# A change to a kernel

A Trainium2 kernel in Tile. Each change is traced through the code before it is run; then its result is given, and at the end why.

## The inputs

From the reference program:

~~~python
D_MODEL = 1024
BATCH = 1
SEQ = 256
DEPTH = 2
CHUNK = 64
Q_BLOCK = 128
ROPE_THETA = 500000.0
HEAD_DIM = 64
MLA_HEADS = 8
DIFF_HEADS = 4
FOX_HEADS = 4
D_MIX = (MLA_HEADS + DIFF_HEADS + FOX_HEADS) * HEAD_DIM
MLA_Q_RANK = 384
MLA_KV_RANK = 256
MLA_NOPE = 64
MLA_ROPE = 32
MLA_V = HEAD_DIM
DIFF_QK = HEAD_DIM // 2
DIFF_V = HEAD_DIM
DIFF_ROT = DIFF_QK // 4
DIFF_W = DIFF_HEADS * HEAD_DIM
FOX_W = FOX_HEADS * HEAD_DIM
IN_SPLITS = (MLA_Q_RANK, MLA_KV_RANK, MLA_ROPE,
             DIFF_W, DIFF_W, DIFF_W,
             FOX_W, FOX_W, FOX_W, FOX_HEADS)
IN_COLS = MLA_Q_RANK + MLA_KV_RANK + MLA_ROPE + 3 * DIFF_W + 3 * FOX_W + FOX_HEADS
N_EXPERTS = 16
N_GROUPS = 4
GROUP_SIZE = N_EXPERTS // N_GROUPS
TOP_K = 2
D_EXPERT = 512
DEEPNORM_ALPHA = (2 * DEPTH) ** 0.25
DEEPNORM_BETA = (8 * DEPTH) ** -0.25
LN_EPS = 1e-5
RMS_EPS = 1e-6
NEG_INF = -1e30
F32 = jnp.float32
DEPTH_2 = 1
QBLK = 128
EPS = 1e-6
REC_HEADS = 4
REC_DK = 128
REC_DV = 128
ATT_HEADS = 8
def setup_inputs(seed=0):
    out = dict(first_inputs(seed))
    for name, value in second_inputs(seed + 1).items():
        if name != "x":
            out[name + "_2"] = value
    return out
def setup_inputs(seed=0):
    import zlib
    import numpy as np
    out = dict(_drawn_inputs(seed))
    spreads = {}
    factors = {'mla_q_norm_g': 8.0,
     'mla_kv_norm_g': 3.451,
     'diff_lam_k1': 3.684,
     'diff_subln_g': 2.792,
     'norm1_g_2': 3.137,
     'norm2_g_2': 5.682,
     'lb_logits_2': 6.311,
     'rec_out_g_2': 8.0,
     'q_norm_g_2': 8.0,
     'k_norm_g_2': 8.0,
     'idx_k_norm_g_2': 3.944,
     'idx_k_norm_b_2': 5.08,
     'attn_out_g_2': 8.0,
     'b_rg_2': 6.687,
     'b_re_2': 8.0}
    for name, (base, spread) in spreads.items():
        noise = np.random.default_rng([zlib.crc32(name.encode()), seed]).standard_normal(out[name].shape)
        drawn = base * np.exp(spread * noise) if base else spread * noise
        out[name] = jnp.asarray(drawn.astype(out[name].dtype))
    for name, factor in factors.items():
        out[name] = (out[name] * factor).astype(out[name].dtype)
    return out
~~~

## The kernel

This version passes the check below. Parts that the changes do not touch are left out, as marked.

~~~python
import math
from contextlib import ExitStack
import numpy as np
import concourse.bass as bass
import concourse.tile as tile
from concourse import mybir
from concourse._compat import with_exitstack
F32 = mybir.dt.float32
F32R = mybir.dt.float32r
BF = mybir.dt.bfloat16
I32 = mybir.dt.int32
U8 = mybir.dt.uint8
# ... lines 13 to 17 left out
D = 1024
P = 128
# ... lines 20 to 30 left out
LATE = (3, 21), (3, 20)
# ... lines 32 to 34 left out
MOE_SEQ = ("wwwqwwwwwwrryxrbwwwwbbwwwwwwwwwrrrbwwwwbbwwwwwwwwwrrrbwwwwbbwwwwwwwwwrrrbwwwwbbwwwwwwwwwwwwwwwwr",
# ... lines 36 to 38 left out
ADA_MX, ADA_TR = ((0, 1, 2, 3), (4, 6, 7, 8, 9), (11,)), (5, 10)
LEVELS = (1, 2, 4, 8, 16, 32, 64)
HALVES = (slice(0, P), slice(P, 3 * P))
class Net:
# ... lines 43 to 45 left out
    def __init__(self, ctx, tc, A, out, dbg=None, stop=None):
# ... lines 47 to 49 left out
        self.cp = en(tc.tile_pool(name="cp", bufs=1))
        self.wp = en(tc.tile_pool(name="wp", bufs=self.NW))
        self.rp = en(tc.tile_pool(name="rp", bufs=self.NR))
        self.bp = en(tc.tile_pool(name="bp", bufs=self.NB))
        self.mp = en(tc.tile_pool(name="mp", bufs=2))
        self.sp = en(tc.tile_pool(name="sp", bufs=2))
# ... lines 56 to 60 left out
    def ps(self, name, tag):
        return self.pp.tile([P, 512], F32, name=name, tag=tag)
    def big(self, shape, name, dt=F32):
        return self.bp.tile(shape, dt, name=name, tag="b")
# ... lines 65 to 94 left out
    def evac(self, out, in_, scale=None, bias=None, eng=None):
        nc = self.nc
        if eng is None:
            eng = "av"[self.flip % 2]
            self.flip += 1
        if eng == "a":
            if bias is not None:
                nc.scalar.activation(out, in_, AF.Identity, bias=bias, scale=1.0 if scale is None else scale)
            else:
                nc.scalar.activation(out, in_, AF.Copy, scale=1.0 if scale is None else scale)
        else:
            if scale is None and bias is None:
                nc.vector.tensor_copy(out, in_)
            elif bias is None:
                nc.vector.tensor_scalar(out, in_, scale, None, op0=ALU.mult)
            else:
                nc.vector.tensor_scalar(out, in_, scale, bias, op0=ALU.mult, op1=ALU.add)
    def loads(self):
# ... lines 113 to 151 left out
    def consts2(self):
        nc, A, cp, c = self.nc, self.A, self.cp, self.c
        ident = c["ident"]
# ... lines 155 to 199 left out
    def lambdas(self):
        nc, c, cp, sp = self.nc, self.c, self.cp, self.sp
# ... lines 202 to 214 left out
    def ln_scale(self, st, eng):
        nc, sp = self.nc, self.sp
# ... lines 217 to 234 left out
    def to_T(self, xn, hT, g, b, i, tag="t"):
        nc = self.nc
        for k4 in range(2):
            pt = self.ps("pt", tag)
            for k in range(4):
                nc.tensor.transpose(pt[:, k * P:(k + 1) * P], xn[:, 4 * k4 + k, :], self.c["ident"])
# ... lines 241 to 244 left out
    def ln_in(self):
        c = self.c
        xn = self.big([P, 2, 8, P], "xn")
        hT = self.big([P, 8, S], "hT")
# ... lines 249 to 270 left out
    def proj(self, ps, w, hT, c0, m, nk=8):
# ... lines 272 to 304 left out
    def proj3(self, n, parts, outs, eng=None, tok=False):
# ... lines 306 to 320 left out
    def tok3(self, n, parts, outs, eng=None):
        yield from self.proj3(n, parts, [(ps, i * P, P, first) for ps, i, first in outs], eng, True)
    def spill(self, hT, i, scale, name, eng=None, tag="t"):
# ... lines 324 to 333 left out
    def rope(self, src, tab, npart, half, scale):
        nc = self.nc
        C, Sg = self.c["C" + tab], self.c["S" + tab]
        if half == 16:
            mask = [(i + 16) % 32 for i in range(32)]
        else:
            mask = [i + 4 if i < 4 else (i - 4 if i < 8 else i) for i in range(32)]
# ... lines 341 to 356 left out
    def softmax(self, sc, E):
        nc, sp = self.nc, self.sp
# ... lines 359 to 373 left out
            nc.tensor.transpose(t[:, j * P:(j + 1) * P], E[:, j * P:(j + 1) * P], self.c["ident"])
# ... lines 375 to 398 left out
    def units(self, nheads, q, k, mask, v, finish, soft=None, norm=None):
        st = {}
        def mk(g):
            def fS():
                ps = self.ps("s", "s")
                self.scores(ps, q(g), k(g), mask)
# ... lines 405 to 432 left out
    def to_tok(self, hT, x, i, scale, eng=None, tag="t"):
        v = x.rearrange("t (q k) -> t k q", k=8)
        for k4 in range(2):
            pt = self.ps("pxt", tag)
            for k in range(4):
                self.nc.tensor.transpose(pt[:, k * P:(k + 1) * P], hT[:, 4 * k4 + k, i * P:(i + 1) * P],
                                         self.c["ident"])
            self.evac(v[:, 4 * k4:4 * k4 + 4, :], pt.rearrange("t (k q) -> t k q", k=4), scale, eng=eng)
# ... lines 441 to 444 left out
    def mixer_loads(self, l):
        pw = self.A["p_w_in"][l]
        W = {}
# ... lines 448 to 456 left out
        for n, src, shape in order:
            W[n] = self.wload(src, shape, "w_" + n)
        W["ada"] = self.ada_loads(ADA_MX[l][:ADA_1[l]])
        W["wo"] = self.out_loads(self.A["p_w_out"][l], OUT[0][0], OUT[0][1])
        return W
# ... lines 462 to 469 left out
    def mixer(self, l, hT, parts, W, ada, mid, tr, load):
# ... lines 471 to 485 left out
        for j in range(2):
            self.proj(pc[j][:, :S], W["w0"], hT, j * P, P)
# ... lines 488 to 496 left out
        xd = [self.spill(hT, i, ALPHA, f"xd{l}") for i in range(2)]
# ... lines 498 to 501 left out
        for _ in self.proj3("w1", parts, [(pc[j][:, :S], j * P, P, True) for j in range(2)]):
# ... lines 503 to 508 left out
        for _ in self.proj3("w2", parts, [(pk[0:36, :S], 128, 36, True), (pc[:, :S], 0, P, True)]):
# ... lines 510 to 519 left out
        def diff_qk(n, dst, sc):
            pd = self.ps("pd", "a")
            yield from self.proj3(n, parts, [(pd[:, j * S:(j + 1) * S], j * P, P, j == 0) for j in range(2)])
# ... lines 523 to 526 left out
        def tok(n, dst):
            pv = self.ps("ptok", "a")
            yield from self.tok3(n, parts, [(pv[:, i * S:(i + 1) * S], i, i == 0) for i in range(2)])
            self.evac(dst.rearrange("p i f -> p (i f)"), pv)
            yield
        fox = {}
        def fox_cum():
            QKf = fox["QKf"] = self.big([P, 2, 4, S], "QKf")
            pcu = self.ps("pcu", "a")
            for h in range(4):
                nc.tensor.matmul(pcu[32 * h:32 * h + 32, :S], c["ident"][r4, 32 + h:33 + h].to_broadcast([4, 32]), ffs[r4],
# ... lines 538 to 541 left out
            for h in range(4):
                q = slice(h * 32, (h + 1) * 32)
                nc.gpsimd.tensor_scalar(QKf[64:96, 0, h, :], cum[q], au[q, 0:1], au[q, 1:2], op0=ALU.mult, op1=ALU.add)
                nc.gpsimd.tensor_scalar(QKf[64:96, 1, h, :], cum[q], au[q, 2:3], au[q, 3:4], op0=ALU.mult, op1=ALU.add)
        def fox_qk(n, t, sc):
            pd = self.ps("pfq", "a")
            yield from self.proj3(n, parts, [(pd[:, j * S:(j + 1) * S], j * P, P, j == 0) for j in range(2)])
            for j in range(4):
                h = slice(j % 2 * 64, j % 2 * 64 + 64)
                self.evac(fox["QKf"][0:64, t, j, :], pd[h, j // 2 * S:j // 2 * S + S], sc)
# ... lines 552 to 554 left out
        xt = []
        def filler():
# ... lines 557 to 559 left out
            for step in FILL[l]:
# ... lines 561 to 571 left out
                elif step == "a":
                    W["ada"] += self.ada_loads(ADA_MX[l][ADA_1[l]:])
                elif step in "123456789":
                    load(int(step))
                elif step == "x":
                    xt.append(self.unspill(xd, "xres"))
                    W["wo"] += self.out_loads(self.A["p_w_out"][l], OUT[0][0], OUT[0][2])
# ... lines 579 to 581 left out
                else:
# ... lines 583 to 585 left out
                    for n in range(2):
                        self.out_mm(acc[i][n], oT, W["wo"], i, n, cc[i], cc[i] + 1)
# ... lines 588 to 590 left out
        r4 = slice(32, 36)
        def forget():
# ... lines 593 to 598 left out
            nc.vector.scalar_tensor_tensor(f1[r4], f1[r4], 0.0, f2[r4], op0=ALU.min, op1=ALU.subtract)
            nc.vector.tensor_tensor_scan(f2[r4], c["one1"][r4].to_broadcast([4, S]), f1[r4], 0.0,
                                         op0=ALU.mult, op1=ALU.add)
        fill = filler()
# ... lines 603 to 606 left out
        for j in range(2):
            pr = self.ps("pr", "o")
            self.proj(pr[:, :S], W["uqr"], cq, j * P, P, 3)
# ... lines 610 to 613 left out
        for hp in range(4):
            pq = self.ps("pq", "s")
            self.proj(pq[:, :S], W["uqn"], cq, hp * P, P, 3)
            for h in range(2):
                self.evac(Qm[0:64, 2 * hp + h, :], pq[h * 64:(h + 1) * 64, :S])
            pk = self.ps("pk", "t")
            self.proj(pk[:, :S], W["ukv"], ckv, hp * P, P, 2)
            for h in range(2):
                self.evac(Km[0:64, 2 * hp + h, :], pk[h * 64:(h + 1) * 64, :S])
            if hp in KMC:
                j = KMC.index(hp)
                nc.scalar.activation(Km[64:96, 4 * j:4 * j + 4, :], kr[0:32, None, :].to_broadcast([32, 4, S]), AF.Copy)
# ... lines 626 to 628 left out
        for i in range(2):
            pv = self.ps("pvm", "o")
            for k in range(2):
                nc.tensor.matmul(pv, ckv[:, k, i * P:(i + 1) * P], W["ukv"][:, k, 512:1024], start=(k == 0),
                                 stop=(k == 1))
            self.evac(vm[:, i].rearrange("p h e -> p (h e)"), pv)
        oT = self.big([P, 8, S], "oT")
        def fin_m(pair, po):
            self.evac(oT[:, pair, :], po[:, :S])
# ... lines 638 to 641 left out
        def mkd(u):
            hh, t = divmod(u, 2)
            hp, g = divmod(u, 4)
            def fS():
                ps = self.ps("sd", "s")
                q = slice(32 * g, 32 * g + 32)
# ... lines 648 to 669 left out
        def fin_f(pair, po):
            self.evac(oT[:, 6 + pair, :], po[:, :S])
# ... lines 672 to 674 left out
        next(fill)
        self.pipe(un, fill, PER, EXT)
        for _ in fill:
            pass
        self.dbg(f"oT{l}", oT)
        xt, wo = xt[0], W["wo"]
# ... lines 681 to 684 left out
        for n in range(2):
            self.add_stats(xt, acc[0][n], 0, n, st)
        self.ln_rest(xt, 0, self.ln_scale(st, "p"), xn)
        st = self.stats()
        for n in range(2):
            a = acc[1][n] if acc[1] else self.ps("pout", "s")
            self.out_mm(a, oT, wo, 1, n, cc[1], 8)
            self.add_stats(xt, a, 1, n, st)
        sc = self.ln_scale(st, "p")
        mid(xn)
        self.ln_rest(xt, 1, sc, xn)
        return xn
    def stats(self):
        return self.sp.tile([P, 2, 6], F32, name="st", bufs=3)
    def add_stats(self, xt, a, i, n, st):
        h = xt[:, i, n * 512:(n + 1) * 512]
        self.nc.vector.tensor_add(h, h, a)
        self.nc.vector.bn_stats(st[:, n, :], h)
    def ln_rest(self, xt, i, sc, xn, eng="av"):
        self.ln_apply([xt[:, i, n * 512:(n + 1) * 512] for n in range(2)], sc, xn[:, i], eng)
    def split(self, xn, parts, i):
        nc = self.nc
        hi, lo = parts
        nc.scalar.activation(hi[:, i], xn[:, i], AF.Copy)
        nc.gpsimd.tensor_tensor(lo[:, i], xn[:, i], hi[:, i].bitcast(F32), op=ALU.subtract)
    def router_mm(self, hT, w, n, pr, i):
        for k in range(8):
            self.nc.tensor.matmul(pr[:, i * n:(i + 1) * n], hT[:, k, i * P:(i + 1) * P], w[:, k, :],
                                  start=(k == 0), stop=(k == 7))
    def router1(self, pr):
        nc, c, sp = self.nc, self.c, self.sp
# ... lines 716 to 728 left out
        mask, _ = self.pick(gs.rearrange("p (i g) -> p i g", i=2), bi, t)
        def gates():
            g = bi
            nc.vector.tensor_tensor(g, sc, mask, op=ALU.mult)
# ... lines 733 to 737 left out
        return mask, gates
    def ranks(self, x, gt, ge, rk):
# ... lines 740 to 742 left out
        nc.vector.tensor_tensor(gt, a, b, op=ALU.is_gt)
# ... lines 744 to 747 left out
    def pick(self, gs, val, t):
        nc, c, sp = self.nc, self.c, self.sp
# ... lines 750 to 752 left out
        nc.gpsimd.tensor_scalar(ing, rg, 0.5, 1.5, op0=ALU.is_lt, op1=ALU.mult)
        tmp, xs = t([2, 4, 4]), t([2, 4])
        nc.vector.scalar_tensor_tensor(tmp.rearrange("p i g j -> p (i g) j"),
                                       rg.rearrange("p i g -> p (i g)")[:, :, None].to_broadcast([P, 8, 4]), 0.5,
                                       val.rearrange("p i (g j) -> p (i g) j", g=4), op0=ALU.is_lt, op1=ALU.mult)
        nc.vector.reduce_sum(xs, tmp.rearrange("p i g j -> p i j g"), axis=AX.X)
        rk = self.ranks(xs, gt, ge, t([2, 4]))
        mask = sp.tile([P, 2, 16], BF, name="p_mask", bufs=1)
        nc.vector.tensor_tensor(mask.rearrange("p i (g j) -> p i g j", g=4),
                                rk[:, :, None, :].to_broadcast([P, 2, 4, 4]),
                                ing[:, :, :, None].to_broadcast([P, 2, 4, 4]), op=ALU.is_lt)
        return mask, xs
    def moe_loads(self, W, SEQ, late):
# ... lines 766 to 771 left out
        def load(upto):
            if isinstance(upto, tuple):
                upto = 4 * order.index(upto) + 4
            for j in jobs[len(w):max(upto, len(w))]:
                pr, n, e, h = seq[j]
                src = W(2 * pr + e)[n]
# ... lines 778 to 783 left out
                    d = k + m // {"w": 1, "b": 1, "r": 2, "4": 2, "2": 4}[pool]
                    srcs[j] = src[:, k:d, :]
                    t.append(self.wload(srcs[j], [d - k, src.shape[2]], name, pool))
                    k = d
                w[seq[j]] = [x[:, k, :] for x in t for k in range(x.shape[1])]
                srcs[j] = t[-1], srcs[j]
        def lend():
            js = [j for j in range(16) if SEQ[j] == "w"][-2:]
            return [x for j in js for x in w[seq[j]]], [srcs[j] for j in js]
        def use(pr, n):
            return [w[pr, n, e, 0] + w[pr, n, e, 1] for e in range(2)]
        return load, use, lend
    def moe(self, blk, loads, parts, g, b, mask, gates_fn, W, yacc, colscale, last, fill=iter(())):
        nc, c, sp = self.nc, self.c, self.sp
        hi, lo = parts
        pp = self.ps("ppos", "o")
        nc.tensor.matmul(pp[:, 0:16], c["tri"], mask[:, 0, :], start=True, stop=True)
        nc.tensor.matmul(pp[:, 16:32], c["onesb"], mask[:, 0, :], start=True, stop=False)
        nc.tensor.matmul(pp[:, 16:32], c["tri"], mask[:, 1, :], start=False, stop=True)
        po1 = sp.tile([P, 2, 16], F32, name="m_po", bufs=1)
        nc.vector.tensor_tensor(po1, pp[:, :32].rearrange("p (i e) -> p i e", i=2), mask, op=ALU.mult)
        Gq, xT = {}, {}
        def onehot(q):
            G = Gq[q] = self.m2([P, 2, 4, 64], "G", F32R)
            for i in range(2):
                nc.vector.tensor_tensor(
                    G[:, i], c["it1"][:, None, 0:64].to_broadcast([P, 4, 64]),
                    po1[:, i, 4 * q:4 * q + 4][:, :, None].to_broadcast([P, 4, 64]), op=ALU.is_equal)
        def gather(q):
            x = xT[q] = self.big([P, 8, 256], "xT")
            for k in range(8):
                pg = self.ps("pg", "st"[k % 2])
                n = 0
                for i in range(2):
                    for part in (hi, lo):
                        nc.tensor.matmul(pg[:, :256], part[:, i, k, :], Gq[q][:, i].rearrange("p e s -> p (e s)"),
                                         start=(n == 0), stop=(n == 3))
                        n += 1
                self.evac(x[:, k, :], pg[:, :256], g[:, k:k + 1], b[:, k:k + 1], "av"[k % 2])
        onehot(0)
        pc = self.ps("pcnt", "o")
        nc.tensor.matmul(pc[0:1, 0:16], c["onesb"][:, 0:1], mask[:, 0, :], start=True, stop=False)
        nc.tensor.matmul(pc[0:1, 0:16], c["onesb"][:, 0:1], mask[:, 1, :], start=False, stop=True)
        cnt = sp.tile([1, 1], F32, name="m_cnt", bufs=1)
        nc.vector.reduce_max(cnt, pc[0:1, 0:16], axis=AX.X)
        flag = sp.tile([1, 1], I32, name="m_flag", bufs=1)
        nc.vector.tensor_scalar(flag, cnt, 64.5, None, op0=ALU.is_gt)
        gather(0)
        for _ in fill:
            pass
        gates = gates_fn()
        nc.scalar.preload_act_table_set("silu_and_others")
        gov = sp.tile([P, 2, 16], F32, name="m_gov", bufs=1)
        nc.gpsimd.tensor_scalar(gov, po1, 64.5, None, op0=ALU.is_gt)
        nc.gpsimd.tensor_tensor(gov, gov, gates, op=ALU.mult)
        gt17 = sp.tile([P, 2, 17], F32, name="m_g17", bufs=1)
        nc.vector.tensor_copy(gt17[:, :, 0:16], gates)
        nc.vector.tensor_copy(gt17[:, :, 16:17], c["tid"][:, :, None])
        load, use, lend = loads
        load(MOE_FIRST[blk])
        self.overflow(parts, g, b, W, flag, gov, yacc, colscale, *lend())
        load((0, 2))
        st = [{} for _ in range(8)]
        def expand(pr, n):
            x, o = xT[pr // 2], (pr % 2) * 128
            pz = self.ps("pz", "a")
            w = use(pr, n)
            for k in range(8):
                for e in range(2):
                    nc.tensor.matmul(pz[64 * e:64 * e + 64, :], x[:, k, o + 64 * e:o + 64 * e + 64], w[e][k],
                                     start=(k == 0), stop=(k == 7), skip_group_check=True)
            if n == 0:
                sil = st[pr]["sil"] = self.m2([P, 512], "sil")
                nc.scalar.activation(sil, pz, AF.Silu)
                if pr == 7 and colscale is None:
# ... lines 859 to 862 left out
        def slots(pr):
# ... lines 864 to 868 left out
            s17 = sp.tile([P, 17], F32, name="m_s17", bufs=2)
# ... lines 870 to 872 left out
            ge = st[pr]["ge"] = sp.tile([P, 1], F32, name="m_ge", bufs=3)
# ... lines 874 to 876 left out
        def turn(pr):
            a = st[pr].pop("a")
            pa = self.ps("pa", "t")
            for f in range(4):
                nc.tensor.transpose(pa[:, f * P:(f + 1) * P], a[:, f * P:(f + 1) * P], c["ident"])
            aT = st[pr]["aT"] = self.m2([P, 4, P], "aT")
            nc.scalar.activation(aT.rearrange("p f t -> p (f t)"), pa, AF.Copy)
        def shrink(pr):
            aT, ge, w = st[pr].pop("aT"), st[pr].pop("ge"), use(pr, 2)
# ... lines 886 to 888 left out
            py = [self.ps("py", "o") for n in range(2)]
# ... lines 890 to 892 left out
            for n, f in order:
                for e in range(2):
                    nc.tensor.matmul(py[n][64 * e:64 * e + 64, :], aT[:, f, 64 * e:64 * e + 64],
                                     w[e][f][:, n * 512:(n + 1) * 512], start=(f == 0), stop=(f == 3),
                                     skip_group_check=True)
            for n in range(2):
                s = slice(n * 512, (n + 1) * 512)
                if colscale is None:
                    nc.scalar.activation(yh[:, s], py[n], AF.Copy, scale=ge)
                    nc.vector.scalar_tensor_tensor(yl[:, s], py[n], ge, yh[:, s].bitcast(F32), op0=ALU.mult,
                                                   op1=ALU.subtract)
                else:
                    yf = self.m2([P, 512], "yf")
                    nc.vector.scalar_tensor_tensor(yf, py[n], ge, colscale[:, s], op0=ALU.mult, op1=ALU.mult)
                    nc.scalar.activation(yh[:, s], yf, AF.Copy)
                    nc.vector.tensor_tensor(yl[:, s], yf, yh[:, s].bitcast(F32), op=ALU.subtract)
        def scatter(pr):
# ... lines 910 to 914 left out
            for (i, n), tag in zip(order, "aass"):
                s = slice(n * 512, (n + 1) * 512)
                pt = self.ps("psc", tag)
                for j, y in enumerate(ys):
                    nc.tensor.matmul(pt, GT[:, i * P:(i + 1) * P], y[:, s], start=(j == 0), stop=(j == 1),
                                     skip_group_check=True)
                nc.vector.tensor_tensor(yacc[:, i, s], yacc[:, i, s], pt, op=ALU.add)
                if pr == 7:
                    last(i, n)
        for pr in range(8):
# ... lines 925 to 929 left out
            turn(pr)
            if pr in GATHER:
                gather(GATHER.index(pr) + 1)
            if pr > 0:
                scatter(pr - 1)
            if pr % 2 == 0 and pr < 6:
                onehot(pr // 2 + 1)
            load((min(pr + 1, 7), 2))
            self.ada_step()
        shrink(7)
        scatter(7)
    def overflow(self, parts, g, b, W, flag, gov, yacc, colscale, places, again):
        nc, c = self.nc, self.c
        v = nc.values_load(flag[0:1, 0:1], min_val=0, max_val=1)
# ... lines 944 to 992 stand in the diff
    def prep2(self):
        nc, c, cp, sp = self.nc, self.c, self.cp, self.sp
        t = self.scratch("prep")
        e = t([8])
        nc.scalar.activation(e, c["ccol"], AF.Exp, scale=-1.0)
        nc.gpsimd.tensor_scalar(e, e, 1.0, None, op0=ALU.add)
        nc.vector.reciprocal(e, e)
        cz = c["cz"] = cp.tile([P, 8], F32, name="cz")
# ... lines 1001 to 1004 left out
        nc.gpsimd.tensor_tensor(ex, c["lbl"], m[:, None, :].to_broadcast([P, 2, 4]), op=ALU.subtract)
# ... lines 1006 to 1013 left out
        self.mcol = cp.tile([P, 6, 8], F32, name="mcol")
# ... lines 1015 to 1034 left out
    def ada(self, blocks, W, tag="t", late=False):
        nc, c = self.nc, self.c
        def rows(j):
            pa = self.ps("pada", tag)
            for k4 in range(2):
                w = W[2 * j + k4]
                for k in range(4):
                    nc.tensor.matmul(pa[32 * k:32 * k + 32, :], c["cz"][:, 4 * k4 + k:4 * k4 + k + 1].to_broadcast([P, 32]), w[:, k, :],
                                     start=(k4 == 0), stop=(k4 == 1), tile_position=(0, 32 * k), skip_group_check=True)
            return pa
        def keep(b, part):
# ... lines 1046 to 1049 left out
            nc.scalar.dma_start(self.adad[seg][:, n * 512:(n + 1) * 512], part[::32, :])
            if whole:
                self.adaq += [lambda: None, lambda: self.column(seg)]
        for j, b in enumerate(blocks):
            self.ada_step()
            pa = rows(j)
            if late:
                yield
            part = self.m2([P, 512], "part")
            nc.scalar.activation(part, pa, AF.Copy)
            keep(b, part)
# ... lines 1061 to 1067 left out
    def total(self, seg):
        nc, c = self.nc, self.c
        r = self.adac[seg]
        o = self.mcol[:, seg, :]
# ... lines 1072 to 1078 left out
    def row_out(self, seg):
        d = self.dp.tile([P, 8], F32, name=f"mrow{seg}")
        self.nc.scalar.dma_start(d, self.mcol[:, seg, :])
        return d
    def row_in(self, d, name):
        g = self.m4([P, D], name)
        self.nc.scalar.dma_start(g, bass.AP(tensor=d.tensor, offset=d.offset, ap=[[0, P], [1, D]]))
        return g
    def mixer2_loads(self):
        pw = self.A["p_w_in_2"]
        W = {}
        o = 0
        for n, w in WIN2_TILES:
            if n == ADA_AT:
                W["ada"] = self.ada_loads(ADA_MX[2])
            W[n] = self.wload(pw[:, o:o + 8 * w].rearrange("p (k f) -> p k f", k=8), [8, w], "w2_" + n)
            o += 8 * w
        W["wo"] = self.out_loads(self.A["p_w_out_2"], OUT[1][0], OUT[1][1])
        return W
    def square2(self, hT, sq, i):
        t = slice(i * P, (i + 1) * P)
        for j in range(2):
            self.nc.scalar.activation(sq[:, 4 * j:4 * j + 4, t], hT[:, 4 * j:4 * j + 4, t], AF.Square)
    def rms2(self, hT, sq, parts, fill):
        nc, c = self.nc, self.c
        hi, lo = parts
# ... lines 1105 to 1107 left out
        for i in range(2):
            t = slice(i * P, (i + 1) * P)
# ... lines 1110 to 1113 left out
        for _ in fill:
            pass
        def low(k):
            nc.vector.scalar_tensor_tensor(lo[:, k, :], xa[:, k, :], self.mcol[:, 0, k:k + 1], hi[:, k, :].bitcast(F32),
                                           op0=ALU.add, op1=ALU.subtract)
        for k in range(8):
            nc.vector.scalar_tensor_tensor(xa[:, k, :], hT[:, k, :], self.mcol[:, 1, k:k + 1], r, op0=ALU.mult, op1=ALU.mult)
            nc.scalar.activation(hi[:, k, :], xa[:, k, :], AF.Identity, bias=self.mcol[:, 0, k:k + 1])
# ... lines 1122 to 1124 left out
    def mixer2(self, xT, hT, W, load):
        nc, c, sp = self.nc, self.c, self.sp
# ... lines 1127 to 1131 left out
        def proj2(n, ps):
            for _ in self.proj3(n, hT, [(ps[:, j * S:(j + 1) * S], j * P, P, j == 0) for j in range(2)]):
# ... lines 1134 to 1137 left out
        def iq_p(j):
            ps = self.ps("piq", "a")
            proj2(f"iq{j}", ps)
            self.evac(flat(iq, j), ps)
        def ik_p():
            ps = self.ps("pik", "a")
            for _ in self.proj3("ik", hT, [(ps[0:72, :S], 0, 72, True)]):
                pass
            ik = ikt[:, 0]
            for h in range(2):
                self.evac(ik[64 * h:64 * h + 64], ps[0:64, :S], eng="av"[h])
            iwT = self.m1([P, S], "iwT")
            nc.vector.tensor_scalar(iwT[64:72], ps[64:72, :S], 8 ** -0.5, 0.125, op0=ALU.mult, op1=ALU.mult)
            iw = sp.tile([P, 16], F32, name="iw", bufs=1)
            def steps():
                pw = self.ps("piw", "o")
                for i in range(2):
                    nc.tensor.transpose(pw[:, i * 8:(i + 1) * 8], iwT[64:72, i * P:(i + 1) * P],
                                        c["ident"][64:72, 64:72])
# ... lines 1157 to 1182 left out
        def six():
            for h in range(8):
                ps = self.ps("six", "s")
                p = slice(64 * (h % 2), 64 * (h % 2) + 64)
# ... lines 1187 to 1189 left out
                for i, s in enumerate(HALVES):
# ... lines 1191 to 1200 left out
        def topk():
            for rd in range(8):
                for i, s in enumerate(HALVES):
                    m8 = sp.tile([P, 8], F32, name=f"m8{i}")
                    nc.vector.max(m8, wkk[:, s])
                    nc.vector.match_replace(wkk[:, s], m8, wkk[:, s], -3e38)
                if rd == 7:
                    wkb = self.m1([P, 384], "wkb", BF)
                    nc.vector.tensor_scalar(wkb, wkk, -2e38, NEG, op0=ALU.is_gt, op1=ALU.mult)
# ... lines 1210 to 1212 left out
        def mod():
            yield from self.ada(ADA_MX[2], W["ada"])
# ... lines 1215 to 1260 left out
        for j, e in enumerate(lfs):
# ... lines 1262 to 1266 left out
        nc.scalar.dma_start(TT, bass.AP(tensor=self.t5.tensor, offset=self.t5.offset + 127,
# ... lines 1268 to 1287 left out
        def proj_tok(n, dst, eng=None):
            pv = [self.ps("ptk", "a") for i in range(2)]
            for j in range(2):
                for _ in self.tok3(f"{n}{j}", hT, [(pv[i][:, j * 256:(j + 1) * 256], i, j == 0) for i in range(2)], eng):
# ... lines 1292 to 1294 left out
            for i in range(2):
                self.evac(dst[:, i, :], pv[i], eng="a")
# ... lines 1297 to 1312 left out
        fill = fill_qk()
        for j in range(2):
            ps = self.ps("pdg", "s")
            for h in range(4):
                t = slice(j * P, (j + 1) * P)
                nc.tensor.matmul(ps[:, h * P:(h + 1) * P], kk[:, h, t], q[:, h, t], start=True, stop=True)
            nc.vector.tensor_tensor(atd[:, j], ps.rearrange("p (h t) -> p h t", h=4),
                                    c["ident"][:, None, :].to_broadcast([P, 4, P]), op=ALU.mult)
# ... lines 1321 to 1323 left out
        def lev_d(lv):
# ... lines 1325 to 1329 left out
            nc.gpsimd.tensor_tensor(mv[:, :, 0, :], ref, bv[:, :, 0, :], op=ALU.subtract)
            if cc < 64:
                nc.gpsimd.tensor_tensor(mv[:, :, 1, :], bv[:, :, 1, :], ref, op=ALU.subtract)
# ... lines 1333 to 1346 left out
        def lev_p(lv):
# ... lines 1348 to 1358 left out
            mask = c["lmask"][:, lv, :].rearrange("p (n two c) -> p n two c", two=2, c=cc)[:, None, :, 1, :]
            nc.vector.copy_predicated(out, mask.to_broadcast([P, 8, n, cc]),
# ... lines 1361 to 1363 left out
        for lv in range(6):
            lev_m(lv)
            lev_d(lv + 1)
            next(fill, None)
            lev_e(lv + 1)
            lev_p(lv)
        for _ in fill:
# ... lines 1371 to 1375 left out
        def cross_d():
# ... lines 1377 to 1379 left out
            nc.gpsimd.tensor_tensor(ch(M, 0), ce(0), ch(bb, 0), op=ALU.subtract)
            nc.gpsimd.tensor_tensor(ch(M, 0), ch(M, 0), ce(1), op=ALU.add)
            nc.gpsimd.tensor_tensor(ch(M, 1), ce(1), ch(bb, 1), op=ALU.subtract)
            nc.gpsimd.tensor_tensor(ch(M, 3), ch(bb, 3), ce(2), op=ALU.add)
        def cross_m():
            M = Ms["x"]
            nc.scalar.activation(M[:, :, P:P + 64], bb[:, :, P:P + 64], AF.Exp)
            for o in (slice(0, P), slice(P + 64, S)):
# ... lines 1388 to 1390 left out
        def cross_p():
# ... lines 1392 to 1395 left out
            nc.scalar.activation(atx, ps.rearrange("p (h t) -> p h t", h=4), AF.Copy)
        hs = {}
        def rec_a(h):
            po = self.ps("por", "o")
            v = slice(h * P, (h + 1) * P)
# ... lines 1401 to 1427 left out
        def omm(a, i, n, c0, c1):
            for cc in range(c0, c1):
                src = sg if cc < 4 else attT
                nc.tensor.matmul(a, src[:, cc % 4, i * P:(i + 1) * P], W["wo"][cc][:, n * 512:(n + 1) * 512],
                                 start=(cc == 0), stop=(cc == 7), skip_group_check=True)
        def fill_r():
# ... lines 1434 to 1457 left out
            gb[2] = self.row_in(gd[1], "g2b")
# ... lines 1459 to 1465 left out
        fill = fill_r()
        self.pipe(un, fill, PER2, EXT2)
        for _ in fill:
            pass
        load(8)
        xt = self.unspill(xd, "xtok")
        W["wo"] += self.out_loads(self.A["p_w_out_2"], OUT[1][0], OUT[1][2])
        g1b, g2b = gb[1], gb[2]
# ... lines 1474 to 1479 left out
        def res(i, accs, xn):
            ss = sp.tile([P, 2], F32, name="ss")
            for n in range(2):
                s = slice(n * 512, (n + 1) * 512)
                t = self.m2([P, 512], "gm")
                nc.vector.tensor_mul(t, accs[n], g1b[:, s])
                nc.vector.tensor_add(xt[:, i, s], xt[:, i, s], t)
                nc.scalar.activation(t, xt[:, i, s], AF.Square, accum_out=ss[:, n:n + 1])
# ... lines 1488 to 1490 left out
            rs = sp.tile([P, 1], F32, name="rs")
# ... lines 1492 to 1495 left out
        def norm(i, xn):
            rs = rss[i]
            for n in range(2):
                self.evac(xn[:, i, :, n * 64:(n + 1) * 64],
                          xt[:, i, n * 512:(n + 1) * 512].rearrange("t (q k) -> t k q", k=8), rs, None, "av"[n])
        c["w20"], c["b20"] = r20[:, :160].rearrange("p (k e) -> p k e", k=8), r20[:, 160:]
        xn = self.big([P, 2, 8, P], "xn3")
        a2, b2 = self.mcol[:, 4, :], self.mcol[:, 3, :]
        pr = self.ps("prt", "o")
        res(0, acc[0], xn)
        h3T = self.big([P, 8, S], "h3T")
        res(1, acc[1], None)
        self.to_T(xn[:, 0], h3T, a2, b2, 0)
        self.router_mm(h3T, c["w20"], 20, pr, 0)
        norm(1, xn)
        parts = self.parts()
        self.split(xn, parts, 0)
        self.to_T(xn[:, 1], h3T, a2, b2, 1)
        self.router_mm(h3T, c["w20"], 20, pr, 1)
        self.split(xn, parts, 1)
        return xt, parts, h3T, pr, g2b
    def router2(self, pr):
        nc, c, sp = self.nc, self.c, self.sp
# ... lines 1519 to 1523 left out
        mask, xs = self.pick(gl, el, t)
        def gates():
# ... lines 1526 to 1528 left out
            nc.vector.tensor_tensor(g2, gl, m[:, :, None].to_broadcast([P, 2, 4]), op=ALU.subtract)
# ... lines 1530 to 1534 left out
            nc.vector.tensor_tensor(e2, el, m[:, :, None].to_broadcast([P, 2, 16]), op=ALU.subtract)
            nc.vector.tensor_scalar(e2, e2, 0.0, None, op0=ALU.min)
            nc.scalar.activation(e2, e2, AF.Exp)
            nc.vector.tensor_tensor(e2, e2, mask, op=ALU.mult)
# ... lines 1539 to 1544 left out
        return mask, gates
    def hparts(self):
        return self.big([P, 8, S], "hhi", F32R), self.big([P, 8, S], "hlo", F32R)
    def parts(self):
        return self.big([P, 2, 8, P], "xhi", F32R), self.big([P, 2, 8, P], "xlo", F32R)
    def run(self):
        A, nc = self.A, self.nc
        self.loads()
        c = self.c
        W = self.mixer_loads(0)
        nc.scalar.preload_act_table_set("silu_and_others")
        hT, hp = self.ln_in()
        for l in range(2):
            nc.gpsimd.tensor_scalar(c["qg", l], c["qg", l], 96 ** -0.5, None, op0=ALU.mult)
        self.wstream([(n, W[n]) for n in WSTREAM])
        self.wahead(2)
        tr = iter(())
        for l in range(2):
            fill = self.ada(ADA_MX[l], W["ada"])
# ... lines 1564 to 1566 left out
            def mid(xn):
                h1.append(self.big([P, 8, S], "h1T"))
# ... lines 1569 to 1571 left out
            We = lambda e: (A["exp_w_gate"][l, e], A["exp_w_up"][l, e], A["exp_w_down"][l, e])
            loads = self.moe_loads(We, MOE_SEQ[0], LATE[0])
            xn = self.mixer(l, hT, hp, W, fill, mid, tr, loads[0])
            h1T, pr = h1[0], pr[0]
            parts = self.parts()
            next(fill, None)
            self.to_T(xn[:, 1], h1T, g, b, 1)
            self.split(xn, parts, 0)
            yacc = self.big([P, 2, D], "yacc")
            self.to_tok(h1T, yacc[:, 0, :], 0, ALPHA, "a", "s")
            self.router_mm(h1T, c["rw"], 16, pr, 1)
            self.dbg(f"h1T{l}", h1T)
            mask, gates = self.router1(pr)
            self.split(xn, parts, 1)
            self.to_tok(h1T, yacc[:, 1, :], 1, ALPHA, "a", "s")
            next(fill, None)
            xn2, sts = [], []
            def last(i, n):
                if i == 0 and n == 0:
                    xn2.append(self.big([P, 2, 8, P], "xn2"))
                if n == 0:
                    sts.append(self.stats())
                nc.vector.bn_stats(sts[i][:, n, :], yacc[:, i, n * 512:(n + 1) * 512])
                if n == 1:
                    self.ln_rest(yacc, i, self.ln_scale(sts[i], LNE), xn2[0], "aa" if i == 0 else "av")
            self.moe(0, loads, parts, g, b, mask, gates, We, yacc, None, last, fill)
            Wa = self.ada_loads(ADA_TR[l:l + 1])
            W = self.mixer_loads(1) if l == 0 else self.mixer2_loads()
            fill = self.ada(ADA_TR[l:l + 1], Wa, "s", l == 0)
            hT = self.big([P, 8, S], "h2T")
            next(fill)
            if l == 0:
                hp = self.hparts()
                self.wstream([(n, W[n]) for n in WSTREAM])
                for i in range(2):
                    self.to_T(xn2[0][:, i], hT, c["ln2_g", l], c["ln2_b", l], i, "ta"[i])
                next(fill)
                for i in range(2):
                    self.hl_tile(hT, hp, i)
                tr = fill
                self.wahead(2)
            else:
                sq = self.big([P, 8, S], "sq2")
                self.wstream([(n, W[n]) for n, _ in WIN2_TILES])
                for i in range(2):
                    self.to_T(xn2[0][:, i], hT, c["ln2_g", l], c["ln2_b", l], i, "ta"[i])
                    self.square2(hT, sq, i)
                hp = self.hparts()
                self.wahead(2)
                self.rms2(hT, sq, hp, fill)
        We = lambda e: (A["w1_2"][0, e], A["w3_2"][0, e], A["w2_2"][0, e])
        loads = self.moe_loads(We, MOE_SEQ[1], LATE[1])
        xt, parts, h3T, pr, g2b = self.mixer2(hT, hp, W, loads[0])
        self.dbg("x1", xt)
        self.dbg("h3T", h3T)
        mask, gates = self.router2(pr)
        def last(i, n):
            s = slice(n * 512, (n + 1) * 512)
            nc.sync.dma_start(self.out[0, i * P:(i + 1) * P, s], xt[:, i, s])
        self.moe(1, loads, parts, self.mcol[:, 4, :], self.mcol[:, 3, :], mask, gates, We, xt, g2b, last)
@with_exitstack
def kernel_body(ctx, tc, A, out, dbg=None, stop=None):
    Net(ctx, tc, A, out, dbg, stop).run()
WIN_TILES = (("w0", 256), ("w1", 256), ("w2", 164), ("dq", 256), ("dk", 256), ("dv", 256), ("fq", 256), ("fk", 256),
             ("fv", 256))
WSTREAM = ("w1", "w2", "dq", "dk", "dv", "fq", "fk", "fv")
WIN2_TILES = (("iq0", 256), ("ik", 72), ("iq1", 256), ("rq0", 256), ("rq1", 256), ("rf0", 256), ("rf1", 256),
              ("rg0", 256), ("rg1", 256), ("ak0", 256), ("ak1", 256), ("aq0", 256), ("aq1", 256), ("av0", 256),
              ("av1", 256), ("ri0", 256), ("ri1", 256))
PACK0 = (("ident", 128), ("ln_in_g", 8), ("ln_in_b", 8), ("freq", 4))
PACK1 = tuple((f"{k}{l}", n) for l in range(2) for k, n in
              (("ln1_g", 8), ("ln1_b", 8), ("ln2_g", 8), ("ln2_b", 8), ("qg", 3), ("kvg", 2), ("sg", 1), ("fb", 1))) + (
# ... lines 1644 to 1647 left out
def host_consts():
    f32 = np.float32
    p = np.arange(P)
    c = {"ident": np.eye(P, dtype=f32)}
# ... lines 1652 to 1673 left out
    for i, cc in enumerate(LEVELS):
# ... lines 1675 to 1681 left out
def host_layout(inp):
# ... lines 1683 to 1736 left out
    parts = []
    for n, w in WIN2_TILES:
        if n == "ik":
            parts.append(w2[:, 4096:4168])
        else:
            a = o[n[:2]] + 256 * int(n[2])
            parts.append(w2[:, a:a + 256])
    out["p_w_in_2"] = tiles(np.concatenate(parts, 1), [n for _, n in WIN2_TILES])
# ... lines 1745 to 1747 left out
def kernel(**inputs):
# ... lines 1749 to 1752 left out
    for name, a in host_layout({n: np.asarray(v) for n, v in inputs.items()}).items():
        arrays[f"in_{name}"] = a
        A[name] = nc.dram_tensor(f"in_{name}", a.shape, mybir.dt.from_np(a.dtype), kind="ExternalInput").ap()
# ... lines 1756 to 1760 left out
~~~

## The check

Each version is built for the chip and then run in the instruction-level simulator with its race detector on. The run must end, and the outputs must be finite and agree with the reference within bounds. A version can fail by a data race, a semaphore race, a deadlock, NaN or inf, wrong values, a read of memory that it has not written, or a refusal by the build. The simulator fills memory that was never written with NaN and refuses most reads of bytes that still belong to an earlier tile. Tile gives a tile its slot at its first write; tiles of one tag take their slots in the order in which the code first writes them, while other ready work may be reordered; a deadlock over slots is found when the kernel is built. The race detector takes semaphore waits and drains, with what follows from them, as order. Queue order serves between TensorE's matmuls and transposes, except in the row-tile case below; on another engine it does not order a compute instruction's write after an earlier compute instruction's read, whatever the distance. It also counts as data races, when nothing orders them, two engines on one PSUM bank and 32-partition quadrant, reads included; two matmuls from different row tiles of one tiling mode into one bank and quadrant; and two Pool instructions in which different Q7 cores both read or both write the same 16 partitions, the cores being counted from each operand's start partition. A wait on an engine's compute instruction covers its earlier compute instructions. Most reads of SBUF or PSUM bytes last written under another tensor's name are refused, padding included.

## Change 1, to the kernel above

~~~diff
--- before.py
+++ after.py
@@ -944,49 +944,53 @@
         with self.tc.If(v > 0):
             govd = self.dp.tile([P, 32], F32, name="govd")
             nc.gpsimd.dma_start(govd, gov.rearrange("p i e -> p (i e)"))
+            hT = [x.rearrange("p (k t) -> p k t", k=4) for x in places[:4]]
+            x = [y.rearrange("p (k t) -> p k t", k=4) for y in places[4:]]
             for i in range(2):
-                hT = [x.rearrange("p (k t) -> p k t", k=4) for x in places[:2]]
+                for j in range(2):
+                    k = slice(4 * j, 4 * j + 4)
+                    nc.vector.tensor_tensor(x[2 * i + j], parts[0][:, i, k].bitcast(F32), parts[1][:, i, k].bitcast(F32),
+                                            op=ALU.add)
+            for i in range(2):
                 for k in range(8):
                     pt = self.ps("opt", "t")
-                    for n, part in enumerate(parts):
-                        nc.tensor.matmul(pt[:, :P], part[:, i, k, :].bitcast(F32), c["ident"],
-                                         start=(n == 0), stop=(n == 1))
-                    self.evac(hT[k // 4][:, k % 4, :], pt[:, :P], g[:, k:k + 1], b[:, k:k + 1])
-                with self.tc.For_i(0, 16) as e:
-                    w3 = W(bass.ds(e, 1))
-                    gc = places[7][:, 0:1]
-                    nc.gpsimd.dma_start(gc, govd[:, bass.ds(e + 16 * i, 1)])
+                    nc.tensor.transpose(pt[:, :P], x[2 * i + k // 4][:, k % 4, :], c["ident"])
+                    self.evac(hT[2 * i + k // 4][:, k % 4, :], pt[:, :P], g[:, k:k + 1], b[:, k:k + 1])
+            gc = self.sp.tile([P, 2, 1], F32, name="m_gc", bufs=1)
+            with self.tc.For_i(0, 16) as e:
+                w3 = W(bass.ds(e, 1))
+                nc.gpsimd.dma_start(gc, govd.rearrange("p (i e) -> p i e", i=2)[:, :, bass.ds(e, 1)])
+                for i in range(2):
                     pz = []
                     for n in range(2):
                         z = self.ps("oz", "a")
                         src = w3[n].rearrange("o (p k) f -> p (o k) f", k=8)
                         for k in range(8):
-                            w = places[2 + k % 2]
+                            w = places[4 + k % 2]
                             nc.gpsimd.dma_start(w, src[:, k, :])
-                            nc.tensor.matmul(z, hT[k // 4][:, k % 4, :], w, start=(k == 0), stop=(k == 7))
+                            nc.tensor.matmul(z, hT[2 * i + k // 4][:, k % 4, :], w, start=(k == 0), stop=(k == 7))
                         pz.append(z)
-                    a = places[4]
+                    a = places[6]
                     nc.scalar.activation(a, pz[0], AF.Silu)
                     nc.vector.tensor_mul(a, a, pz[1])
                     pa = self.ps("opa", "t")
                     for f in range(4):
                         nc.tensor.transpose(pa[:, f * P:(f + 1) * P], a[:, f * P:(f + 1) * P], c["ident"])
-                    aT = places[5].rearrange("p (f t) -> p f t", f=4)
-                    nc.scalar.activation(aT.rearrange("p f t -> p (f t)"), pa, AF.Copy)
+                    nc.scalar.activation(a, pa, AF.Copy)
                     src = w3[2].rearrange("o (c p) f -> p (o c) f", p=P)
                     for n in range(2):
                         py = self.ps("opy", "o")
                         s = slice(n * 512, (n + 1) * 512)
                         for f in range(4):
-                            w = places[2 + f % 2]
+                            w = places[4 + f % 2]
                             nc.gpsimd.dma_start(w, src[:, f, s])
-                            nc.tensor.matmul(py, aT[:, f, :], w, start=(f == 0), stop=(f == 3))
+                            nc.tensor.matmul(py, a[:, f * P:(f + 1) * P], w, start=(f == 0), stop=(f == 3))
                         if colscale is None:
-                            nc.vector.scalar_tensor_tensor(yacc[:, i, s], py, gc, yacc[:, i, s], op0=ALU.mult,
+                            nc.vector.scalar_tensor_tensor(yacc[:, i, s], py, gc[:, i], yacc[:, i, s], op0=ALU.mult,
                                                            op1=ALU.add)
                         else:
-                            t = places[6]
-                            nc.vector.scalar_tensor_tensor(t, py, gc, colscale[:, s], op0=ALU.mult, op1=ALU.mult)
+                            t = places[7]
+                            nc.vector.scalar_tensor_tensor(t, py, gc[:, i], colscale[:, s], op0=ALU.mult, op1=ALU.mult)
                             nc.vector.tensor_add(yacc[:, i, s], yacc[:, i, s], t)
             for t, src in again:
                 nc.gpsimd.dma_start(t, src)
~~~

### Trace

1. The hunk, in order:
- The `hT` views move out of the i loop and now cover `places[:4]`. New `x` views cover `places[4:]`.
- Four new `nc.vector.tensor_tensor` adds write `x[2 * i + j]` from both `parts`, bitcast to F32.
- The two accumulating matmuls against `ident` become one `nc.tensor.transpose` into `pt` (tag "t"). `evac` writes `hT[2 * i + k // 4]`.
- `gc` changes from `places[7][:, 0:1]` to an `sp` tile [P, 2, 1], `bufs=1`. One DMA per expert fills both columns.
- One `For_i(0, 16)` replaces two, with the Python i loop inside it.
- Weight buffers move from places 2/3 to 4/5, `a` from 4 to 6, `t` from 6 to 7. `aT` disappears, and `pa` is copied back over `a`.

2. Are there eight places of 512 columns? The old body used `places[7]`, and `lend()` joins the lists of two "w" jobs. The old `hT` used the view `(k t)` with k=4 on places 0 and 1. The old `w`, `a` and `t` used places 2, 3, 4 and 6 against [P,512] operands, and place 5 was viewed with f=4. Place 7 now serves as `t` and as an `x` view, so it needs full width. `lend()` takes four slices from each of two jobs, and the slices of one job come from `x[:, k, :]` of one source width. Places 4 to 7 therefore share the width shown for 4, 5 and 6, which is 512.

3. The adds. For i=0, j=0: `parts[0][:, 0, 0:4]` is [P,4,128], `parts[1]` is the same shape, and the output is place 4 viewed as [P,4,128]. For i=0, j=1 the output is place 5 with k 4..7. For i=1 the outputs are places 6 and 7. Every index 0..3 is written once. All operands are in SBUF and start at partition 0, so VectorE's different-quadrant hazard does not arise. `split` already reads `hi` through `.bitcast(F32)`. The sum is hi + lo, the value the two accumulated identity matmuls formed. `lo` came from the subtraction in `split`, so the fp32 sum recovers `xn` up to rounding of `lo`. The values stand.

4. Could an add write place 4 while the expert weight load into that tile is still in flight? The tile was loaded by a wload under `load(MOE_FIRST[blk])`, and the add is a write after a write to the same tracked tile. The old code had the same kind of hazard when `evac` wrote places 0 and 1 and a DMA wrote place 2. Tracking follows tile accesses, so the add gets a wait on the load. The bytes also keep their own tile's name, because `x` is a view of it.

5. Transposes. i=0, k=0 reads `x[0][:, 0, :]`; k=5 reads `x[1][:, 1, :]`; i=1, k=7 reads `x[3][:, 3, :]`. The input is [128 tokens, 128 features] F32, `ident` is F32, and `pt[:, :P]` is F32, 512 bytes in one bank. The result is features by tokens, matching the old `part.T @ ident`. Each transpose is whole in one instruction, so no partial accumulation group remains. `evac` writes hT index 0, 1, 2 or 3, with per-partition `g` and `b` as before. The destination places 0..3 are disjoint from sources 4..7, so no evacuation destroys an `x` still to be read.

6. Do the loop's weight DMAs hit `x` too early? In trip e=0 the DMA into `places[4]` follows 16 transposes, four of which read place 4. This is a write after a read between a DMA queue and TensorE on a tracked tile, so Tile supplies the wait. After that no instruction reads `x`. `hT` in places 0..3 is only read for all 16 trips. Closed.

7. The `gc` tile. Its first write is the gpsimd DMA in the loop body; its readers are four DVE ops per trip. Source: `govd` [P,32] viewed as [P,2,16], sliced at e to [P,2,1], that is DRAM columns e and 16+e. At e=0 these are 0 and 16, at e=7 they are 7 and 23, at e=15 they are 15 and 31, all in bounds. The old index was `e + 16 * i`, the same columns. The destination is [P,2,1] with both elements written, so no NaN remains. The DMA is 4-byte runs, 256 of them, with no cast, and the outer dimension of 128 comes from partitions.

8. Does trip e+1 overwrite `gc` while trip e's DVE ops read it? The default back edge drains and barriers all engines, so the reads of trip e are complete. Within a trip, the write precedes the reads through tracking. Creation outside the loop with a first write inside is the unusual point. The slot is taken at the write, every accessor lies in the same body, and the only later claim on this one-slot tile is the next `overflow` call, after these reads. No printed line keeps a second `gc` alive meanwhile. Space grows by 8 bytes, padded to 32 per partition, which is small.

9. `gc[:, i]` is [P,1], a legal fp32 pointer scalar for `scalar_tensor_tensor`. `py` is the only PSUM tensor input, beside `yacc` or `colscale` in SBUF. Fine.

10. `a` reused in place. Silu writes place 6, the multiply by `pz[1]` updates it, and four transposes read columns 0..511 into `pa`. Then `nc.scalar.activation(a, pa, AF.Copy)` overwrites it. Could the copy outrun a transpose? It reads all of `pa`, so it needs all four transposes done, and they are also the last readers of old `a`. The matmuls then take `a[:, f * P:(f + 1) * P]`, the same block as old `aT[:, f, :]`. For i=1, Silu rewrites place 6 after the i=0 matmuls by a tracked write after read.

11. PSUM slots. A body now takes "a" four times, "t" twice, "o" four times. At i=1 the first "oz" needs an i=0 slot, whose last reader is Silu or the multiply; neither waits on anything of i=1. With two live `z` tiles at a time, demand is unchanged, and no cycle forms. `opt` uses are finished before the loop.

12. Weight buffers: k=0 to place 4, k=1 to place 5, k=2 to place 4 again, after matmul k=0 read it. Down weights alternate likewise. Place 7 as `t` is written and read only by DVE, with the same-engine wait tracked. At the end `again` reloads both whole lent tiles, covering all eight places whatever their use.

13. Arithmetic order: each token block still adds experts 0..15 in sequence into `yacc[:, i, s]`. Interleaving the blocks does not mix them. Both token blocks keep their own `hT` pair, 2i and 2i+1.

14. Weighing: no step found a fault. The riskiest new access is the `gc` DMA into a tile created outside the loop. It closes on `gc` being filled at the top of every body, before its readers, with the back edge ordering reuse. A remaining doubt is how the builder places that tile's release around the loop. The forecast is that the version passes.

Verdict before the run: it passes the check (chance of passing: 83 in 100).

### Result

The version passed the check. It also gave the right result on a Trainium2 chip.

## Why change 1 passed

A near version deadlocked:

~~~text
DeadlockException: Deadlock detected!
Tile we_1873 (needed by I-1874, InstDMACopy from kernel.py::93) is waiting for a slot of tag 'b' of pool 'bp' (bufs=7); all of that tag's slots are held by h1T_1619, we_1861, we_1871, xT_1772, xhi_1649, xlo_1650, yacc_1684.
If the tiles on a line above must be live at the same time, raise bufs= for their tag or give some of them another tag.
  line 1752, in kernel: with tile.TileContext(nc) as tc:
~~~

From that version to this one (the hunks that bear on the fault; 6 others are left out):

~~~diff
--- before.py
+++ after.py
@@ -794,5 +794,5 @@
             return [w[pr, n, e, 0] + w[pr, n, e, 1] for e in range(2)]
         return load, use, lend
-    def moe(self, blk, loads, parts, hT, g, b, mask, gates_fn, W, yacc, colscale, last, fill=iter(())):
+    def moe(self, blk, loads, parts, g, b, mask, gates_fn, W, yacc, colscale, last, fill=iter(())):
         nc, c, sp = self.nc, self.c, self.sp
         hi, lo = parts
@@ -844,5 +842,5 @@
         load, use, lend = loads
         load(MOE_FIRST[blk])
-        self.overflow(hT, W, flag, gov, yacc, colscale, *lend())
+        self.overflow(parts, g, b, W, flag, gov, yacc, colscale, *lend())
         load((0, 2))
         st = [{} for _ in range(8)]
@@ -941,5 +939,5 @@
         shrink(7)
         scatter(7)
-    def overflow(self, hT, W, flag, gov, yacc, colscale, places, again):
+    def overflow(self, parts, g, b, W, flag, gov, yacc, colscale, places, again):
         nc, c = self.nc, self.c
         v = nc.values_load(flag[0:1, 0:1], min_val=0, max_val=1)
@@ -947,7 +945,19 @@
             govd = self.dp.tile([P, 32], F32, name="govd")
             nc.gpsimd.dma_start(govd, gov.rearrange("p i e -> p (i e)"))
+            hT = [x.rearrange("p (k t) -> p k t", k=4) for x in places[:4]]
+            x = [y.rearrange("p (k t) -> p k t", k=4) for y in places[4:]]
+            for i in range(2):
+                for j in range(2):
+                    k = slice(4 * j, 4 * j + 4)
+                    nc.vector.tensor_tensor(x[2 * i + j], parts[0][:, i, k].bitcast(F32), parts[1][:, i, k].bitcast(F32),
+                                            op=ALU.add)
+            for i in range(2):
+                for k in range(8):
+                    pt = self.ps("opt", "t")
+                    nc.tensor.transpose(pt[:, :P], x[2 * i + k // 4][:, k % 4, :], c["ident"])
+                    self.evac(hT[2 * i + k // 4][:, k % 4, :], pt[:, :P], g[:, k:k + 1], b[:, k:k + 1])
+            gc = self.sp.tile([P, 2, 1], F32, name="m_gc", bufs=1)
             with self.tc.For_i(0, 16) as e:
                 w3 = W(bass.ds(e, 1))
-                gc = places[3].rearrange("p (i f) -> p i f", i=2)[:, :, 0:1]
                 nc.gpsimd.dma_start(gc, govd.rearrange("p (i e) -> p i e", i=2)[:, :, bass.ds(e, 1)])
                 for i in range(2):
@@ -957,9 +967,9 @@
                         src = w3[n].rearrange("o (p k) f -> p (o k) f", k=8)
                         for k in range(8):
-                            w = places[k % 3]
+                            w = places[4 + k % 2]
                             nc.gpsimd.dma_start(w, src[:, k, :])
-                            nc.tensor.matmul(z, hT[:, k, i * P:(i + 1) * P], w, start=(k == 0), stop=(k == 7))
+                            nc.tensor.matmul(z, hT[2 * i + k // 4][:, k % 4, :], w, start=(k == 0), stop=(k == 7))
                         pz.append(z)
-                    a = places[4]
+                    a = places[6]
                     nc.scalar.activation(a, pz[0], AF.Silu)
                     nc.vector.tensor_mul(a, a, pz[1])
@@ -1590,5 +1599,5 @@
                 if n == 1:
                     self.ln_rest(yacc, i, self.ln_scale(sts[i], LNE), xn2[0], "aa" if i == 0 else "av")
-            self.moe(0, loads, parts, h1T, g, b, mask, gates, We, yacc, None, last, fill)
+            self.moe(0, loads, parts, g, b, mask, gates, We, yacc, None, last, fill)
             Wa = self.ada_loads(ADA_TR[l:l + 1])
             W = self.mixer_loads(1) if l == 0 else self.mixer2_loads()
~~~

The place that could most easily have broken is the seven-slot tag "b". In `moe`, `load(MOE_FIRST[blk])` comes before `self.overflow(...)`. Whatever big tile `overflow` reads must stay live across those loads.

Here it reads `parts` and rebuilds the transposed activations in lent weight tiles: the adds on `parts[0][:, i, k].bitcast(F32)`, then `nc.tensor.transpose(pt[:, :P], x[2 * i + k // 4][:, k % 4, :], c["ident"])`. Those parts must stay anyway, because later `gather` calls read `hi` and `lo`. The last printed uses of `h1T` come before `moe`, so its slot can pass to a weight tile.

The near version passed `h1T` into `moe` and read it in `overflow` with `hT[:, k, i * P:(i + 1) * P]`. Its message lists `h1T_1619` beside `xhi_1649`, `xlo_1650`, `yacc_1684`, `xT_1772`, `we_1861` and `we_1871`: all seven slots. `we_1873` likely belongs to the loads ahead of `overflow`. It waits for a slot, while the read that would free `h1T` comes later in the code.

The rule comes from the message. The kernel before this change also rebuilt from `parts`, and that protected it.

The trace in hindsight. The forecast was right. Steps 3 to 6 decided it: the sum, the transposes and the reuse of places 4 to 7 hold.

The trace never counted tag "b", nor asked what `overflow` keeps live across `load(MOE_FIRST[blk])`; that was the near version's fault.

Step 2's "four slices from each of two jobs" and step 12's "covering all eight places" rest on left-out lines of `moe_loads`. Step 11's reuse of an i=0 slot assumes an unprinted PSUM pool size.

The successful build settles the doubt in step 14 about the slot of `gc` around the loop. The printed lines do not show whether any expert's count exceeded 64.5 in the check or on the chip, so values inside the `If` may not have been exercised.

To carry over. When a late or conditional block reads a large tile, count the slots of its tag across every load issued before that block. Reading tiles that later code needs anyway adds no holder, while reading one otherwise finished can close a cycle.
